# A change to a kernel

A Trainium2 kernel in raw Bass for eight cores. Each change is traced through the code before it is run; then its result is given, and at the end why.

## The inputs

From the reference program:

~~~python
D_MODEL = 1024
BATCH = 1
SEQ = 512
DEPTH = 1
HEAD_DIM = 128
GDN_HEADS = 4
GDN_QK = GDN_HEADS * HEAD_DIM
GDN_V = GDN_HEADS * HEAD_DIM
GDN_CONV = 4
GDN_CHUNK = 64
NSA_HEADS = 4
NSA_KV_GROUPS = 1
NSA_HPG = NSA_HEADS // NSA_KV_GROUPS
NSA_Q = NSA_HEADS * HEAD_DIM
NSA_KV = NSA_KV_GROUPS * HEAD_DIM
CMP_LEN = 32
CMP_STRIDE = 16
SLC_BLOCK = 64
SLC_TOPK = 16
WINDOW = 512
NSA_Q_BLOCK = 64
FORCE_SCORE = 1.0e4
MEM_LEN = 256
XA_HEADS = 4
XA_HEAD_DIM = D_MODEL // XA_HEADS
D_FF = ((8 * D_MODEL // 3 + 255) // 256) * 256
ROPE_THETA = 10000.0
LN_EPS = 1e-5
RMS_EPS = 1e-6
NEG = -1.0e30
ATTN_SCALE = HEAD_DIM ** -0.5
DN_ALPHA = (2 * DEPTH) ** 0.25
DN_BETA = (8 * DEPTH) ** -0.25
IN_SPLITS = (3 * GDN_QK, GDN_V, GDN_HEADS, GDN_HEADS, NSA_Q, 6 * NSA_KV, 3 * NSA_HEADS, D_MODEL, D_MODEL)
N_IN = sum(IN_SPLITS)
kernel_name = "hybrid_gdn_nsa_deepnorm_block"
~~~

The reference program's inputs, by name, type and shape, before any split over the cores:

~~~text
x: float32 [1, 512, 1024]
mem: float32 [1, 256, 1024]
positions: int32 [1, 512]
w_in: float32 [1, 1024, 5396]
gdn_conv_w: float32 [1, 4, 1536]
gdn_a_log: float32 [1, 4]
gdn_dt_bias: float32 [1, 4]
gdn_norm_w: float32 [1, 128]
cmp_pos_k: float32 [1, 32, 128]
cmp_pos_v: float32 [1, 32, 128]
cmp_k_w1: float32 [1, 4096, 128]
cmp_k_w2: float32 [1, 128, 128]
cmp_v_w1: float32 [1, 4096, 128]
cmp_v_w2: float32 [1, 128, 128]
w_up_gdn: float32 [1, 512, 1024]
w_up_nsa: float32 [1, 512, 1024]
w_mix_out: float32 [1, 1024, 1024]
ln1_g: float32 [1, 1024]
ln1_b: float32 [1, 1024]
xa_wq: float32 [1, 1024, 1024]
xa_wk: float32 [1, 1024, 1024]
xa_wv: float32 [1, 1024, 1024]
xa_wo: float32 [1, 1024, 1024]
ln2_g: float32 [1, 1024]
ln2_b: float32 [1, 1024]
ffn_w_gate: float32 [1, 1024, 2816]
ffn_w_up: float32 [1, 1024, 2816]
ffn_w_down: float32 [1, 2816, 1024]
ln3_g: float32 [1, 1024]
ln3_b: float32 [1, 1024]
~~~

## The kernel

This version passes the check below. Parts that the changes do not touch are left out, as marked.

~~~python
from contextlib import ExitStack
import numpy as np
import concourse.bass as bass
from concourse import mybir
F32 = mybir.dt.float32
BF16 = mybir.dt.bfloat16
F32R = mybir.dt.float32r
I32 = mybir.dt.int32
ALU = mybir.AluOpType
ACT = mybir.ActivationFunctionType
AX_X = mybir.AxisListType.X
NCORES = 8
P = 128
S, D, ML = 512, 1024, 256
T = S // NCORES
OWN = S - T
KD = D // P
R = S // P
H = 4
HD = 128
XH = 4
XD = D // XH
FF = 2816
FH = FF // 2
JF = FH // P
FB, FA = (512, 512, 384), (0, 512, 1024)
# ... lines 27 to 32 stand in the diff
GDN_CONV = 4
CMP_LEN, CMP_STRIDE = 32, 16
N_CMP = S // CMP_STRIDE - CMP_LEN // CMP_STRIDE + 1
ALPHA = 2.0 ** 0.25
COL_QG, COL_K, COL_V, COL_Z = 0, H * HD, 2 * H * HD, 3 * H * HD
COL_A = 4 * H * HD
COL_QN = COL_A + 2 * H
COL_KV6 = COL_QN + H * HD
COL_GN = COL_KV6 + 6 * HD
COL_GA = COL_GN + 3 * H
COL_GB = COL_GA + D
C_IDENT, C_UPPER, C_ONES, C_PAIR, C_LEVEL = 0, P, 2 * P, 3 * P, 4 * P
# ... lines 45 to 54 left out
C_END = C_ROWS + 8
# ... lines 56 to 69 left out
STREAM += [(name, i) for name, loads in (("upb", 2), ("upa", 2), ("mix", 4), ("xq", 4), ("xk", 4),
                                         ("xv", 4), ("xo", 4), ("ff", 3 * KD), ("down", JF)) for i in range(loads)]
PLACE = {load: n for n, load in enumerate(STREAM)}
N_RING_STREAM = PLACE["ff", 0]
NRING = 6
FRESH = {("cmp", 1): 6, ("mix", 2): 8, ("mix", 3): 7, ("xq", 1): 9, ("xq", 2): 10, ("xq", 3): 11, ("xk", 0): 12, ("xk", 1): 13,
         ("xk", 2): 14, ("xk", 3): 15, ("xv", 0): 16, ("xv", 1): 17, ("xv", 2): 18, ("xv", 3): 19, ("ff", 11): 20}
HELD = {("ff", 12): ("upa", 0)}
NSLOT = NRING + len(FRESH)
def slots_in_order():
    slot, before, oldest = [], [], 0
    for n, load in enumerate(STREAM):
# ... lines 82 to 84 left out
        elif load in HELD:
# ... lines 86 to 93 left out
    return slot, before, [slot[:n].count(slot[n]) + 1 for n in range(len(STREAM))]
SLOT, BEFORE, TURN = slots_in_order()
class Chain:
    def __init__(self, eng, sem):
        self.eng, self.sem, self.n = eng, sem, 0
    def do(self, ins):
        self.n += 1
        ins.then_inc(self.sem, 1)
    def wait(self):
        self.eng.wait_ge(self.sem, self.n)
# ... lines 104 to 110 stand in the diff
            return ctx.enter_context(nc.semaphore(name))
        KB = 1024
        base = 16512
        def reg(name, shape, at_kb, dt=F32):
            n = 4 * int(np.prod(shape[1:]))
            assert base + int(at_kb * KB) + n <= nc.sbuf_usable_end, (name, at_kb)
            return nc.alloc_sbuf_tensor_at(name, shape, dt, offset=base + int(at_kb * KB))
        cst = reg("cst", [P, C_END], 0)
        vecT = cst[:, C_VEC:C_VEC + 113]
        small = reg("small", [P, 352], 7.75)
# ... lines 121 to 123 left out
        RT, AT = 17.25, 65.25
# ... lines 125 to 132 left out
        GT = BT + 28
# ... lines 134 to 200 left out
        xn = reg("xn", [P, 512], AT + 36)
# ... lines 202 to 205 left out
        mT = reg("mT", [P, KD, ML], GT)
# ... lines 207 to 216 left out
        mN = slots[SLOT[PLACE["upa", 0]]].rearrange("p (m d) -> p m d", m=2)
        def sm(a, n):
            return small[:, a:a + n]
        dtb, alog, abg = cst[:, C_DTB:C_DTB + 4], cst[:, C_ALOG:C_ALOG + 4], sm(8, 80)
# ... lines 221 to 230 left out
        def const(c, n=P):
            return cst[:, c:c + n]
        ident, upper, ones, pair = const(C_IDENT), const(C_UPPER), const(C_ONES), const(C_PAIR)
# ... lines 234 to 236 left out
        banks = ctx.enter_context(nc.psum_tensor("banks", [P, 8, 512], F32))
        pb = [banks[:, n, :] for n in range(8)]
        x_loaded = [sem(f"x{n}_loaded") for n in range(5)]
        first_loaded, second_loaded = sem("first_loaded"), sem("second_loaded")
        slot_loaded = [sem(f"slot{n}_loaded") for n in range(NSLOT)]
        ring_used = sem("ring_used")
        cst_loaded, xown_loaded, mem_loaded, ln_rows, ln_gain, out_stored = (sem(k) for k in (
            "cst_loaded", "xown_loaded", "mem_loaded", "ln_rows", "ln_gain", "out_stored"))
        zeroed = sem("zeroed")
        g_spread, sums_made, sums_hi, sums_lo, pick_done = (sem(k) for k in (
            "g_spread", "sums_made", "sums_hi", "sums_lo", "pick_done"))
        own_cut = sem("own_cut")
        x_hi, x_lo, w_hi, w_lo, win_ps, win_out = (sem(k) for k in ("x_hi", "x_lo", "w_hi", "w_lo", "win_ps", "win_out"))
        act_chain, dve_chain = sem("act_chain"), sem("dve_chain")
        abg_loaded, abg_t, abg_tcopied, abg_ps, abg_copied = (
            sem(k) for k in ("abg_loaded", "abg_t", "abg_tcopied", "abg_ps", "abg_copied"))
        rope_arg, rope_act, rope_done = sem("rope_arg"), sem("rope_act"), sem("rope_done")
        pads_zero, conv_done, kv_silu = sem("pads_zero"), sem("conv_done"), sem("kv_silu")
        sq_done, sq_ps, ss_done = (sem(k) for k in ("sq_done", "sq_ps", "ss_done"))
        scal_dve, scal_act, g_ready, gc_ps, gc_done = (sem(k) for k in ("scal_dve", "scal_act", "g_ready", "gc_ps", "gc_done"))
        k_ps, v_tps, kn_done, vn_done = (sem(k) for k in ("k_ps", "v_tps", "kn_done", "vn_done"))
        own_out, own_turn_ps, own_turned, qn_roped = (sem(k) for k in ("own_out", "own_turn_ps", "own_turned", "qn_roped"))
        qrn_done, q_l2, qdec_done = (sem(k) for k in ("qrn_done", "q_l2", "qdec_done"))
        win_roped, blk_done, hc4_done, h_ps, h_done, kc_done, vs_ps, vs_done = (sem(k) for k in (
            "win_roped", "blk_done", "hc4_done", "h_ps", "h_done", "kc_done", "vs_ps", "vs_done"))
        gcb_ps, dmin_done, expq_done, dexp_done, dmask_done, kq_ps, attn_done, kk_ps, a2_done = (sem(k) for k in (
            "gcb_ps", "dmin_done", "expq_done", "dexp_done", "dmask_done", "kq_ps", "attn_done", "kk_ps", "a2_done"))
        a2_odd, x_odd = sem("a2_odd"), sem("x_odd")
        x_zero, diag_cut, blk_inv = sem("x_zero"), sem("diag_cut"), sem("blk_inv")
        diag_back = sem("diag_back")
        z_ps, zi_done, x_ps, xi_done, y_ps, yi_done, wt_ps, wt_done = (sem(k) for k in (
            "z_ps", "zi_done", "x_ps", "xi_done", "y_ps", "yi_done", "wt_ps", "wt_done"))
        v_ps, v_done, st_ps, st_done, o_ps, osq_done, orn_done, oa_done = (sem(k) for k in (
            "v_ps", "v_done", "st_ps", "st_done", "o_ps", "osq_done", "orn_done", "oa_done"))
# ... lines 271 to 283 stand in the diff
        def head(h, n=P):
            return slice(h * n, (h + 1) * n)
        def chunk(c):
            return slice(c * P, (c + 1) * P)
        def part(p):
            return slice(256 * p, 256 * p + 256)
        def odd(t, l):
            return t.rearrange("p (q two b) -> p q two b", two=2, b=1 << l)[:, :, 1, :]
        def even(t, l):
            return t.rearrange("p (q two b) -> p q two b", two=2, b=1 << l)[:, :, 0, :]
# ... lines 294 to 320 left out
        def _(sp):
            def load(n):
                name, i = STREAM[n]
                if BEFORE[n] is not None:
                    old, old_i = STREAM[BEFORE[n]]
                    if old == "win":
                        sp.wait_ge(w_lo, split_after(2 * old_i + 1))
                    else:
                        sp.wait_ge(ring_used, used(old, old_i))
                if name == "ff":
                    src = ffn_main[i // 3 * 2 + i % 3] if i % 3 < 2 else ffn_rest[i // 3]
                else:
                    src = ffn_down[i] if name == "down" else stream[n]
                sp.dma_start(slots[SLOT[n]][:, 0:src.shape[-1]], src).then_inc(slot_loaded[SLOT[n]], 16)
            def loads(first, end):
                for n in range(PLACE[first], PLACE[end]):
                    load(n)
            def x_part(n):
                sp.dma_start(xraw[:, X_PARTS[n]:X_PARTS[n + 1], :], xT[:, X_PARTS[n]:X_PARTS[n + 1], :]).then_inc(x_loaded[n], 16)
            def w_part(p, done):
                cols = slice(2 * P * W_PARTS[p], 2 * P * W_PARTS[p + 1])
                sp.dma_start(slots[0][:, cols], stream[0][:, cols]).then_inc(done, 16)
# ... lines 343 to 350 left out
            sp.dma_start(abg_w[:, :, :], w_abg).then_inc(abg_loaded, 16)
            load(1)
            sp.dma_start(posi[:, :], pos[0].partition_broadcast(P)).then_inc(cst_loaded, 16)
            sp.dma_start(w2s[:, :, :], w2).then_inc(cst_loaded, 16)
            sp.dma_start(cst[:, :], table).then_inc(cst_loaded, 16)
            load(2)
            loads(("q", 0), ("cmp", 1))
            sp.wait_ge(v_tps, H)
            loads(("cmp", 1), ("mix", 2))
            sp.wait_ge(win_ps, N_WIN - 1)
            load(PLACE["mix", 2])
            sp.wait_ge(kq_ps, 1)
            loads(("mix", 3), ("xq", 1))
            sp.wait_ge(z_ps, 2 * H)
            load(PLACE["xq", 1])
            sp.wait_ge(vs_ps, 2)
            load(PLACE["xq", 2])
            sp.wait_ge(qn_roped, 1)
            sp.wait_ge(kc_done, 3)
            load(PLACE["xq", 3])
            sp.wait_ge(z_ps, H * len(LEVELS))
            load(PLACE["xk", 0])
            sp.wait_ge(own_turned, 3)
            sp.wait_ge(wt_ps, H)
            load(PLACE["xk", 1])
            sp.wait_ge(st_ps, R - 1)
            load(PLACE["xk", 2])
            sp.wait_ge(v_ps, R)
            loads(("xk", 3), ("xv", 2))
# ... lines 380 to 389 stand in the diff
            loads(("ff", 12), ("down", 0))
            for j in range(JF):
                load(PLACE["down", j])
            for p in range(2):
                sp.wait_ge(ln_done, 4 + p + 1)
                sp.dma_start(out[:, part(p)], xn[:, part(p)]).then_inc(out_stored, 16)
            sp.wait_ge(out_stored, 32)
        @block.gpsimd
        def _(pool):
            for part_of_x in range(5):
# ... lines 400 to 421 left out
            pool.dma_start(mT[:, :, :], memT).then_inc(mem_loaded, 16)
            pool.wait_ge(z_ps, H * len(LEVELS))
            pool.dma_start(xown[:, :], x_own).then_inc(xown_loaded, 16)
        @block.tensor
        def _(pe):
            mm, turn = nc.tensor.matmul, nc.tensor.transpose
# ... lines 428 to 439 left out
            def window_step(n, k):
                (hi, lo), c, ps = w_buffers(n), chunk(k), tile_bank(n)
# ... lines 442 to 459 left out
            def half_load(bank, lhsT, name, i, first, last_load):
# ... lines 461 to 465 left out
                last.then_inc(ring_used, 1)
            def parted(name, w, lhsT, first, last):
                order = [(p, k) for p in range(2) for k in range(2)] if last else [(p, k) for k in range(2) for p in range(2)]
                for p, k in order:
                    for hf in range(2):
                        at = 1024 * k + 512 * hf + 256 * p
                        ins = mm(pb[PAIR[name][p]][head(hf, T), part(p)], lhsT(k), w[:, at:at + 256], start=first and k == 0,
                                 stop=last and k == 1)
                    if last and (p, k) == (0, 1):
                        ins.then_inc(half_done, 1)
                ins.then_inc(ring_used, 1)
            def wait_turned(n, p):
                pe.wait_ge(turn_done, 2 * (n - 1) + p + 1)
            def halves(bank, lhsT, name, loads):
                for i in range(loads):
                    half_load(bank, lhsT, name, i, 0, loads - 1)
            def parted_halves(lhsT, name, loads, turned=None, on_residual=False):
                for i in range(loads):
# ... lines 484 to 500 stand in the diff
                if name == "q":
                    w = ring_wait(name, i)
                    for k in range(4):
                        last = mm(pb[4][0:T + GDN_CONV - 1, :], xo[:, 4 * i + k, :], w[:, 512 * k:512 * k + 512],
                                  start=i == 0 and k == 0, stop=i == 1 and k == 3)
                    last.then_inc(ring_used, 1)
                else:
                    half_load({"zn": 5, "ga": 6, "gb": 7}[name], own, name, i, 0, 3)
            def turn_keys(h):
                pe.wait_ge(*((kv_silu, 1), (abg_copied, 3), (kn_done, 2), (kn_done, 4))[h])
# ... lines 511 to 513 left out
                for c in range(R):
                    last = turn(pb[2 + h % 2][:, chunk(c)], kvT[:, h, chunk(c)], ident)
                last.then_inc(k_ps, 1)
            def turn_values(h):
# ... lines 518 to 520 left out
                for c in range(R):
                    last = turn(pb[2 + h % 2][:, chunk(c)], kvT[:, H + h, chunk(c)], ident)
# ... lines 523 to 528 left out
            def keys_keys(h):
                pe.wait_ge(*((expq_done, 3), (expq_done, 4), (a2_done, 1), (a2_done, 2))[h])
                for c in range(R):
                    last = mm(pb[2 + h % 2][:, chunk(c)], kvT[:, h, chunk(c)], kvT[:, h, chunk(c)], start=True, stop=True)
                last.then_inc(kk_ps, 1)
            def own_turns():
                n = T + GDN_CONV - 1
                pe.wait_ge(own_out, 1)
                for h in range(H):
                    last = turn(pb[4][:, head(h)][:, 0:n], qraw[0:n, head(h)], ident[0:n, 0:n])
                last.then_inc(own_turn_ps, 1)
                pe.wait_ge(own_out, 2)
                for h in range(H):
                    last = turn(pb[5][:, head(h)], znraw[:, head(h)], ident)
                last.then_inc(own_turn_ps, 1)
            def compress(half):
                w = [ring_wait("cmp", 2 * half + n) for n in range(2)]
                for l in range(16):
                    for n in range(2):
                        g = 2 * n + l % 2
                        last = mm(pb[4][head(g, 32), 0:P], blk[:, n, 16 * half + l, :], w[n][:, chunk(l)],
                                  start=half == 0 and l < 2, stop=half == 1 and l >= 14)
                        if l == 15:
                            last.then_inc(ring_used, 1)
            pe.wait_ge(zeroed, 2)
            for _ in range(16):
# ... lines 555 to 565 left out
            for c in range(R):
                mm(pb[3][:, head(c, 20)], abgT[:, chunk(c)], groups, start=True, stop=True)
# ... lines 568 to 618 left out
            for h in range(H):
                last = mm(pb[2][:, head(h, T)], kvT[:, h, chunk(R - 1)], qn[:, h, :], start=True, stop=True)
# ... lines 621 to 627 left out
            def half_products(n, h):
                for c in range(R):
                    last = mm(pb[5][head(c % 2, T), head(2 * h + c // 2, T)], A2Todd[LEVELS[n]][:, h, c, :],
                              even(Xinv[:, h, chunk(c)], LEVELS[n]), start=True, stop=True)
                last.then_inc(z_ps, 1)
            def turn_odd(n, k, h):
                pe.wait_ge(x_odd, H * n + k + 1)
                for m in range(2):
                    last = turn(pb[h][:, chunk(m)], Xodd[:, h, 2 * m:2 * m + 2, :].rearrange("p c j -> p (c j)"), ident)
                last.then_inc(y_ps, 1)
            def merge(n, k, h):
                pe.wait_ge(yi_done, H * n + k + 1)
                pe.wait_ge(zi_done, H * n + k + 1)
                for m in range(2):
                    last = mm(pb[h][:, chunk(m)], Yodd[:, h, m, :], Zodd[:, h, m, :, :].rearrange("p g j -> p (g j)"),
                              start=True, stop=True)
                last.then_inc(x_ps, 1)
            def turn_branch_values(n):
                pe.wait_ge(own_out, 3 + n)
                for c in range(R):
                    last = turn(pb[6 + n][:, chunk(c)], nsaT[:, 2 + n, chunk(c)], ident)
# ... lines 649 to 683 left out
            for h in range(H):
                pe.wait_ge(xi_done, H + h + 1)
                for c in range(R):
                    last = turn(pb[h][:, chunk(c)], Xinv[:, h, chunk(c)], ident)
# ... lines 688 to 693 left out
            for h in range(H):
                pe.wait_ge(yi_done, 2 * H + h + 1)
                for c in range(R):
                    last = mm(pb[h][T:P, head(c, T)], A2T[:, h, c * P + T:(c + 1) * P], even(Xinv[:, h, chunk(c)], 6),
# ... lines 698 to 709 left out
            for h in range(H):
                pe.wait_ge(yi_done, 3 * H + h + 1)
                for c in range(1, R):
                    last = mm(pb[h][:, chunk(c)], kdec[:, h, chunk(c)], Yinv[:, h, chunk(c)], start=True, stop=True)
                last.then_inc(wt_ps, 1)
            def turn_probs(i):
                pe.wait_ge(s_p, i + 1)
                for k in range(R):
                    last = turn(pb[4 + i][:, chunk(k)], pn[:, i, chunk(k)], ident)
                last.then_inc(pt_ps, 1)
            def v_intra(c):
                if c >= 2:
                    pe.wait_ge(v_done, 2 * (c - 1))
                for h in range(H):
                    last = mm(pb[c % 2][:, head(h)], Yinv[:, h, chunk(c)], vnat[:, h, chunk(c)],
# ... lines 725 to 727 left out
            def branch(b, ks):
                pe.wait_ge(pt_done, 2 * b + 2)
                for k in ks:
                    last = mm(ob, vn[:, b, chunk(k)], pT[:, b, k, :], start=False, stop=(b, k) == (1, R - 1))
# ... lines 732 to 735 left out
            for c in range(R):
                if c:
                    for h in range(H):
                        if h % 2 == 0:
                            pe.wait_ge(st_done, 2 * (c - 1) + h // 2 + 1)
                        last = mm(pb[c % 2][:, head(h)], wTneg[:, h, chunk(c)], state[:, h, :], start=False,
                                  stop=h == H - 1)
                    last.then_inc(v_ps, 1)
                if c == 0:
                    pe.wait_ge(cs_p, 2)
                    for g in range(2):
                        last = turn(pb[3][0:32, chunk(g)], pc[:, g, :], ident)
# ... lines 748 to 753 left out
                if c < R - 1:
                    for h in range(H):
                        if h % 2 == 0:
                            pe.wait_ge(v_done, 2 * c + h // 2 + 1)
                        last = mm(pb[2][:, head(h)], ktail[:, h, chunk(c)], vnew[:, h, :], start=True, stop=True)
# ... lines 759 to 765 left out
                mm(pb[3][:, head(h, T)], state[:, h, :], q_dec[:, h, :], start=h == 0, stop=False)
            pe.wait_ge(v_done, 2 * R)
            for h in range(H):
                last = mm(pb[3][:, head(h, T)], vnew[:, h, :], attn[:, h, :], start=False, stop=h == H - 1)
            last.then_inc(o_ps, 1)
            branch(1, range(R)).then_inc(ob_ps, 1)
            pe.wait_ge(osq_done, 2)
            mm(pb[1][:, 0:H * T], ones, o_sq.rearrange("p h t -> p (h t)"), start=True, stop=True).then_inc(sq_ps, 1)
            open_sums("mix")
            pe.wait_ge(ob_done, 1)
# ... lines 776 to 781 stand in the diff
            def norm_rows(n, v):
                rows = slice(32 * (n - 1), 32 * (n - 1) + KD)
                for j in range(4):
                    for hf in range(2):
                        pick = ident[rows, rows][:, 4 * hf + j:4 * hf + j + 1].to_broadcast([KD, T])
                        last = mm(pb[NORM_BANKS[n - 1][v]][head(hf, T), chunk(j)], pick,
                                  cst[rows, C_NORMS + P * v:C_NORMS + P * (v + 1)], start=True, stop=True)
                last.then_inc(ln_rows, 1)
            def norm_turn(n, bank_pair):
                norm_rows(n, 0)
# ... lines 792 to 800 stand in the diff
            turn_halves((3, 7), xqH, halves_out, 1)
            def turn_qk(h):
                pe.wait_ge(qk_done, h + 1)
                for j in range(4):
                    last = turn(pb[h][:, chunk(j)], qkH[:, h, chunk(j)], ident)
                last.then_inc(qkt_ps, 1)
            def mem_scores(g):
                for k in range(KD):
                    last = mm(pb[4 + g][:, 0:ML], qkT[:, k, 2 * g:2 * g + 2, :].rearrange("p h t -> p (h t)"), mT[:, k, :],
                              start=k == 0, stop=k == KD - 1)
                last.then_inc(s_ps, 1)
            def turn_px(g):
                pe.wait_ge(s_p, 4 + g + 1)
                for m in range(2):
                    last = turn(pb[7][:, chunk(m)], px[:, g, chunk(m)], ident)
                last.then_inc(pt_ps, 1)
            def mix_memory(g, ks):
                pe.wait_ge(pt_done, 4 + g + 1)
                for k in ks:
                    for m in range(2):
                        at = (k % 2) * ML + g * P
                        last = mm(pb[k // 2][:, at:at + P], mN[:, m, chunk(k)], pxT[:, m, chunk(g)], start=m == 0, stop=m == 1)
                    if g == 1 and k % 2:
                        last.then_inc(pm_ps, 1)
# ... lines 825 to 830 stand in the diff
            pe.wait_ge(qkt_done, 2)
            mem_scores(0)
            turn_qk(3)
# ... lines 834 to 840 stand in the diff
            mix_memory(0, range(4, KD))
            mix_memory(1, range(KD))
            for n in range(4):
                w = ring_wait("xv", n)
                pe.wait_ge(pm_done, n + 1)
                order = [(c, k) for c in range(2) for k in range(2)] if n == 3 else [(c, k) for k in range(2) for c in range(2)]
                for c, k in order:
                    i = 2 * n + k
                    for hf in range(2):
                        h = 2 * hf + c
                        last = mm(pb[PAIR["xv"][c]][head(hf, T), part(c)], pmT[:, i, head(h, T)],
                                  w[:, 1024 * k + XD * h:1024 * k + XD * h + XD], start=i == 0, stop=i == KD - 1)
                    if n == 3 and (c, k) == (0, 1):
                        last.then_inc(half_done, 1)
                last.then_inc(ring_used, 1)
            turn_halves((0, 1), yH, halves_out, 2)
            pe.wait_ge(residual_put, 4)
# ... lines 858 to 860 left out
            for k in range(KD):
                x = xnT[:, k % 4, k // 4, :]
                for i in range(3):
                    if 3 * k + i in (0, 2):
                        wait_turned(TURN_N2, (3 * k + i) // 2)
                    w = ring_wait("ff", 3 * k + i)
# ... lines 867 to 876 left out
                    last.then_inc(ring_used, 1)
            for i in range(3):
                pe.wait_ge(ff_done, i + 1)
                for j in range(4 * i, min(4 * i + 4, JF)):
                    last = turn(pb[HT_BANK[i]][:, chunk(j % 4)], hH[:, chunk(j)], ident)
                last.then_inc(ht_ps, 1)
            pe.wait_ge(residual_put, 6)
# ... lines 884 to 890 left out
        def _(act):
            ch = Chain(act, act_chain)
            act.wait_ge(zeroed, 2)
            act.activation(warm, zeros[:, 0:1], ACT.Copy)
            def w_high(n):
# ... lines 896 to 901 left out
                act.activation(w_buffers(n)[0], tile_weights(n), ACT.Copy).then_inc(w_hi, 1)
            def first_high(p):
                act.wait_ge((first_loaded, second_loaded, slot_loaded[0])[p], 16)
                raw, hi, _ = first_weights(p)
                act.activation(hi, raw, ACT.Copy).then_inc(w_hi, 1)
            def tile_out(n):
                act.wait_ge(win_ps, n + 1)
                if n < 2 * H:
# ... lines 910 to 912 left out
                    act.activation(pads[:, n % 4, 16:16 + S], tile_bank(n), ACT.Copy).then_inc(win_out, 1)
                else:
                    act.activation(nsaT[:, NSA_AT[n - 2 * H], :], tile_bank(n), ACT.Copy).then_inc(win_out, 1)
# ... lines 916 to 918 left out
            for k in range(KD):
# ... lines 920 to 922 left out
                act.activation(xh[:, k, :], xraw[:, k, :], ACT.Copy).then_inc(x_hi, 1)
# ... lines 924 to 928 left out
            act.activation(abgT[:, :], pb[2], ACT.Copy).then_inc(abg_tcopied, 1)
# ... lines 930 to 932 left out
            act.activation(pick_r[:, :, :], cst[:, C_ROWS + 4:C_ROWS + 8].unsqueeze(2).to_broadcast([P, H, P]), ACT.Copy)\
# ... lines 934 to 950 left out
            def key_squares(h):
# ... lines 952 to 954 left out
                for c in range(R):
                    u = c * H + h
                    last = act.activation(squared[:, c, :], pb[2 + h % 2][:, chunk(c)], ACT.Square, accum_out=ss[:, u:u + 1])
# ... lines 958 to 964 left out
            act.activation(sums_r[:, :], sums.rearrange("p c i -> p (c i)"), ACT.Copy).then_inc(sums_hi, 1)
# ... lines 966 to 976 left out
            act.wait_ge(ring_used, used("q", 1))
            act.activation(qraw[0:T + GDN_CONV - 1, :], pb[4][0:T + GDN_CONV - 1, :], ACT.Copy).then_inc(own_out, 1)
            act.wait_ge(ring_used, used("zn", 3))
            act.activation(znraw[:, :], pb[5], ACT.Copy).then_inc(own_out, 1)
# ... lines 981 to 983 left out
            act.activation(qrT, pb[4].rearrange("p (h t) -> p h t", h=H)[:, :, 0:T + GDN_CONV - 1], ACT.Copy).then_inc(own_turned, 1)
            act.wait_ge(own_turn_ps, 2)
            act.activation(znT, pb[5].rearrange("p (h t) -> p h t", h=H), ACT.Copy).then_inc(own_turned, 1)
# ... lines 987 to 1007 left out
            for a in range(2):
                out_piece, in_piece = diag_pieces(a)
                act.activation(out_piece, in_piece, ACT.Copy).then_inc(diag_cut, 1)
# ... lines 1011 to 1013 left out
            for a in range(2):
                out_piece, in_piece = inverse_pieces(a)
                act.activation(out_piece, in_piece, ACT.Copy).then_inc(blk_inv, 1)
            act.wait_ge(ring_used, used("cmp", 3))
            act.activation(hc4[:, :], pb[4][:, 0:P], ACT.Copy).then_inc(hc4_done, 1)
            tile_out(13)
            def odd_turned(n, k, h):
                act.wait_ge(y_ps, H * n + k + 1)
                act.activation(Yodd[:, h, :, :].rearrange("p n i -> p (n i)"), pb[h][:, 0:2 * P], ACT.Copy).then_inc(yi_done, 1)
            for h in range(H):
                odd_turned(0, h, h)
            act.wait_ge(ring_used, used("ga", 3))
            act.activation(gA[:, :], pb[6], ACT.Sigmoid).then_inc(own_out, 1)
            act.wait_ge(ring_used, used("gb", 3))
            act.activation(gB[:, :], pb[7], ACT.Sigmoid).then_inc(own_out, 1)
            act.activation(zT[:, :, :], znT[:, :, 0:T], ACT.Silu).then_inc(own_turned, 1)
            def branch_values(n):
                act.wait_ge(vs_ps, n + 1)
                act.activation(vn[:, n, :], pb[6 + n], ACT.Copy).then_inc(vs_done, 1)
# ... lines 1033 to 1039 left out
            for h in range(H):
                act.wait_ge(y_ps, 2 * H + h + 1)
                act.activation(Yinv[:, h, :], pb[h], ACT.Copy).then_inc(yi_done, 1)
# ... lines 1043 to 1054 left out
            for h in range(H):
                act.wait_ge(wt_ps, h + 1)
                act.activation(wTneg[:, h, P:S], pb[h][:, P:S], ACT.Copy, scale=-1.0).then_inc(wt_done, 1)
            score_exp(3)
            def probs_turned(i):
                act.wait_ge(pt_ps, i + 1)
                act.activation(pT[:, i // 2, :, chunk(i % 2)], pb[4 + i].rearrange("p (k q) -> p k q", k=R), ACT.Copy)\
                   .then_inc(pt_done, 1)
            act.wait_ge(ct_ps, 1)
            act.activation(pcT[:, :], pb[3][0:32, 0:2 * P], ACT.Copy).then_inc(ct_done, 1)
# ... lines 1065 to 1069 left out
            act.activation(oT[:, :, :], o3, ACT.Copy).then_inc(osq_done, 1)
            act.activation(o_sq[:, :, :], o3, ACT.Square).then_inc(osq_done, 1)
            act.wait_ge(ob_ps, 1)
            act.activation(obT[:, :, :], pb[4][:, 0:2 * P].rearrange("p (h t) -> p h t", h=H), ACT.Copy).then_inc(ob_done, 1)
            act.wait_ge(sq_ps, 2)
            act.activation(o_sq[:, :, :], pb[1][:, 0:H * T].rearrange("p (h t) -> p h t", h=H), ACT.Sqrt,
                           scale=1.0 / HD, bias=eps_rms).then_inc(orn_done, 1)
            def residual(name, old):
                for p in range(2):
                    act.activation(pb[PAIR[name][p]][:, part(p)], old[:, part(p)], ACT.Copy, scale=ALPHA).then_inc(residual_put, 1)
            def turned(n, tile, bank_pair):
                for p in range(2):
                    act.wait_ge(turn_ps, 2 * (n - 1) + p + 1)
# ... lines 1083 to 1091 stand in the diff
                act.activation(gain_rows[:, :], pb[NORM_BANKS[n - 1][0]], ACT.Copy).then_inc(ln_gain, 1)
                act.wait_ge(ln_var, n)
# ... lines 1094 to 1099 stand in the diff
                        act.wait_ge(half_done, PART_OF[name])
                    else:
                        act.wait_ge(ring_used, used(name, 3))
                    act.activation(tile[:, part(p)], pb[PAIR[name][p]][:, part(p)], ACT.Copy).then_inc(halves_out, 1)
            parts_out("xq", xqH)
            turned(TURN_Q, xqT, (3, 7))
            qk5 = qkT.rearrange("p (f j) h t -> p j f h t", f=2)
            def qk_out(h):
                act.wait_ge(ring_used, used("xk", h))
                act.activation(qkH[:, h, :], pb[4 + h], ACT.Copy).then_inc(qk_done, 1)
            def qk_turned(h):
                act.wait_ge(qkt_ps, h + 1)
                act.activation(qk5[:, :, :, h, :], pb[h].rearrange("p (j f t) -> p j f t", j=4, f=2),
                               ACT.Copy).then_inc(qkt_done, 1)
            for h in range(XH):
                qk_out(h)
                if h:
                    qk_turned(h - 1)
            qk_turned(XH - 1)
            for g in range(2):
                act.wait_ge(s_max, 4 + g + 1)
                act.activation(px[:, g, :], pb[4 + g][:, 0:ML], ACT.Exp, bias=xst[:, g:g + 1], scale=XD ** -0.5,
                               accum_out=xst[:, 2 + g:3 + g]).then_inc(s_exp, 1)
                act.wait_ge(pt_ps, 4 + g + 1)
# ... lines 1124 to 1137 stand in the diff
                act.activation(silu_t[:, FA[b]:FA[b] + FB[b]], pb[FF_BANK[0][b]][:, 0:FB[b]], ACT.Silu).then_inc(ff_silu, 1)
            for i in range(3):
                act.wait_ge(ht_ps, i + 1)
                n = min(4, JF - 4 * i)
                act.activation(hT[:, 4 * i:4 * i + n, :, :].rearrange("p j f t -> p (j f t)"), pb[HT_BANK[i]][:, 0:n * P],
                               ACT.Copy).then_inc(ht_done, 1)
            std(3)
        @block.vector
        def _(dve):
            ch = Chain(dve, dve_chain)
# ... lines 1148 to 1227 left out
            dve.tensor_tensor(sums[:, :, :], pb[2][:, P:2 * P].unsqueeze(1).to_broadcast([P, R, P]),
                              cst[:, C_ROWS:C_ROWS + R].unsqueeze(2).to_broadcast([P, R, P]), ALU.mult).then_inc(sums_made, 1)
# ... lines 1230 to 1262 left out
            def decay_min(h):
                dve.wait_ge(gcb_ps, h + 1)
                for c in range(R):
                    u = c * H + h
                    last = dve.tensor_scalar(decay[:, h, chunk(c)], pb[2 + h % 2][:, chunk(c)], gcgl[:, u:u + 1], 0.0,
# ... lines 1268 to 1298 left out
            def matrices(h):
                dve.wait_ge(dmask_done, h + 1)
                dve.wait_ge(kk_ps, h + 1)
                for c in range(R):
                    u = c * H + h
                    last = dve.scalar_tensor_tensor(out=A2T[:, h, chunk(c)], in0=pb[2 + h % 2][:, chunk(c)],
                                                    scalar=beta[:, u:u + 1], in1=decay[:, h, chunk(c)], op0=ALU.mult, op1=ALU.mult)
# ... lines 1306 to 1315 left out
            def inverse_of_blocks():
                half_of = [cst[:, C_HALF + n:C_HALF + n + 1] for n in range(4)]
# ... lines 1318 to 1379 left out
            dve.wait_ge(ring_used, used("cmp", 3))
# ... lines 1381 to 1410 left out
            def spread(n, h):
                dve.wait_ge(z_ps, H * n + H)
                dve.tensor_tensor(Zodd[:, h, :, :, :],
                                  pb[5][:, chunk(h)].rearrange("p (n j) -> p n j", n=2).unsqueeze(2).to_broadcast([P, 2, 2, T]),
# ... lines 1415 to 1461 left out
            for c in range(R):
# ... lines 1463 to 1465 left out
                for p in range(2):
                    two = slice(2 * p, 2 * p + 2)
                    dve.tensor_tensor(vnew[:, two, :], pb[c % 2][:, part(p)].rearrange("p (h d) -> p h d", h=2),
                                      beta[:, c * H + 2 * p:c * H + 2 * p + 2].unsqueeze(2).to_broadcast([P, 2, HD]),
                                      ALU.mult).then_inc(v_done, 1)
                if c < R - 1:
                    probs(c + 1)
                    dve.wait_ge(st_ps, c + 1)
                    for p in range(2):
                        two = slice(2 * p, 2 * p + 2)
                        ps = pb[2][:, part(p)].rearrange("p (h d) -> p h d", h=2)
# ... lines 1477 to 1484 left out
            dve.wait_ge(orn_done, 1)
# ... lines 1486 to 1491 left out
            dve.wait_ge(ring_used, used("upb", 1))
            dve.wait_ge(own_out, 4)
            ch.link(dve.tensor_tensor(yH[:, :], gB[:, :], pb[5], ALU.mult))
            for p in range(2):
                if p == 0:
                    dve.wait_ge(half_done, PART_OF["upa"])
                else:
                    dve.wait_ge(ring_used, used("upa", 1))
                ch.link(dve.tensor_tensor(gA[:, part(p)], gA[:, part(p)], pb[PAIR["upa"][p]][:, part(p)], ALU.mult))
                dve.tensor_tensor(yH[:, part(p)], yH[:, part(p)], gA[:, part(p)], ALU.add).then_inc(y_done, 1)
            def norm(n, name, last_load):
                gain, shift = gain_rows[:, :], pb[NORM_BANKS[n - 1][1]]
                rows = [pb[PAIR[name][p]][:, part(p)] for p in range(2)]
                dve.wait_ge(half_done, PART_OF[name])
                ch.do(dve.bn_stats(lnst[:, 0:6], rows[0]))
                dve.wait_ge(ring_used, used(name, last_load))
# ... lines 1508 to 1518 left out
                def centred(p):
                    ch.do(dve.scalar_tensor_tensor(out=xn[:, part(p)], in0=rows[p], scalar=lnpm[:, 0:1], in1=gain[:, part(p)],
                                                   op0=ALU.subtract, op1=ALU.mult))
                def scaled(p):
                    dve.scalar_tensor_tensor(out=xn[:, part(p)], in0=xn[:, part(p)], scalar=lnrs, in1=shift[:, part(p)],
                                             op0=ALU.mult, op1=ALU.add).then_inc(ln_done, 1)
                centred(0)
                if n == 3:
                    centred(1)
                dve.wait_ge(ln_std, n)
                ch.do(dve.reciprocal(lnrs, lnsd))
                dve.wait_ge(ln_rows, 2 * n)
                ch.wait()
                scaled(0)
                if n < 3:
                    centred(1)
# ... lines 1535 to 1540 stand in the diff
                dve.tensor_scalar(xst[:, g:g + 1], xst[:, 6 + g:7 + g], -XD ** -0.5, None, ALU.mult).then_inc(s_max, 1)
                dve.wait_ge(s_exp, 4 + g + 1)
                ch.link(dve.reciprocal(xst[:, 4 + g:5 + g], xst[:, 2 + g:3 + g]))
                dve.tensor_scalar(px[:, g, :], px[:, g, :], xst[:, 4 + g:5 + g], None, ALU.mult).then_inc(s_p, 1)
            for i in range(4):
                dve.wait_ge(pm_ps, i + 1)
                dve.tensor_copy(pmT[:, 2 * i:2 * i + 2, :].rearrange("p k q -> p (k q)"), pb[i]).then_inc(pm_done, 1)
            norm(2, "xo", 3)
            for b in range(3):
                dve.wait_ge(ring_used, used("ff", 3 * KD - 2 + b // 2))
# ... lines 1551 to 1554 left out
def constant_table(core, vecs, dt_bias, a_log, norms):
# ... lines 1556 to 1558 left out
    for v, a in enumerate(norms):
        rows, at = 32 * (v // 2), C_NORMS + P * (v % 2)
        t[rows:rows + KD, at:at + P] = a.reshape(KD, P)
# ... lines 1562 to 1568 left out
    half = np.arange(P) % 2
    for n in range(2):
        t[:, C_HALF + n], t[:, C_HALF + 2 + n] = half == n, -1.0 * (half == n)
# ... lines 1572 to 1574 left out
    before = S - (core + 1) * T
# ... lines 1576 to 1585 left out
    half = P // 2
    inv = np.float32(10000.0) ** (-np.arange(half, dtype=np.float32) / np.float32(half))
    t[:, C_INVF] = np.concatenate([inv, inv])
    t[:, C_SGN] = np.where(np.arange(P) < half, 1.0, -1.0)
    t[:, C_EPSQ], t[:, C_EPSRMS], t[:, C_EPSLN] = RMS_EPS * P, RMS_EPS, LN_EPS
    return t
def in_halves(a):
    return np.ascontiguousarray(np.concatenate([a[:, :D // 2], a[:, D // 2:]], axis=0))
def weight_stream(w_in, cmp_k_w1, cmp_v_w1, w_up_gdn, w_up_nsa, w_mix_out, xa_wq, xa_wk, xa_wv, xa_wo):
    def rows(w):
        k = w.shape[0] // P
        return w.reshape(k // 2, 2, P, D).transpose(0, 2, 1, 3).reshape(k // 2, P, 2 * D)
    kv6 = w_in[:, COL_KV6:COL_KV6 + 6 * HD].reshape(D, 6, HD)[:, [0, 1, 2, 4, 3, 5]].reshape(D, 6 * HD)
    window = np.concatenate([w_in[:, COL_K:COL_V + H * HD], kv6], axis=1)
    window = window.reshape(KD, P, N_WIN // 2, 2, P).transpose(2, 1, 3, 0, 4)
    by_chunk = window[0][:, ::-1].transpose(0, 2, 1, 3).reshape(P, 2 * D)
    window = window.reshape(N_WIN // 2, P, 2 * D)
    window[0] = by_chunk
    q = w_in[:, 0:H * HD].reshape(2, 4, P, 512).transpose(0, 2, 1, 3).reshape(2, P, 2048)
    zn = np.concatenate([w_in[:, COL_Z:COL_Z + H * HD], w_in[:, COL_QN:COL_QN + H * HD]], axis=1)
    cmp = np.stack([cmp_k_w1, cmp_v_w1]).reshape(2, 2, 16, P, P).transpose(1, 0, 3, 2, 4).reshape(4, P, 2048)
    loads = {"win": window, "q": q, "zn": rows(zn), "ga": rows(w_in[:, COL_GA:COL_GA + D]),
             "gb": rows(w_in[:, COL_GB:COL_GB + D]), "cmp": cmp, "upb": rows(w_up_nsa), "upa": rows(w_up_gdn),
             "mix": rows(w_mix_out), "xq": rows(xa_wq), "xk": rows(xa_wk.T), "xv": rows(xa_wv), "xo": rows(xa_wo)}
    return np.ascontiguousarray(np.stack([loads[name][i] for name, i in STREAM[:N_RING_STREAM]]))
def kernel(x, mem, positions, w_in, gdn_conv_w, gdn_a_log, gdn_dt_bias, gdn_norm_w, cmp_pos_k, cmp_pos_v,
# ... lines 1612 to 1615 left out
    x, mem, positions, w_in = (np.asarray(a) for a in (x, mem, positions, w_in))
    w = w_in[0]
    stream = weight_stream(w, *(np.asarray(a)[0] for a in (cmp_k_w1, cmp_v_w1, w_up_gdn, w_up_nsa, w_mix_out, xa_wq, xa_wk,
                                                           xa_wv, xa_wo)))
    gate, up, down = (np.asarray(a)[0] for a in (ffn_w_gate, ffn_w_up, ffn_w_down))
    halves = [a.reshape(KD, P, 2, FH) for a in (gate, up)]
    wide = np.stack([a[..., 0:1024].reshape(KD, P, 2, 2, 512).transpose(0, 1, 3, 2, 4) for a in halves], axis=1)
    ffn_main = np.ascontiguousarray(wide.reshape(2 * KD, P, 2048))
    ffn_rest = np.ascontiguousarray(np.stack([a[..., 1024:] for a in halves], axis=2).reshape(KD, P, 4 * FB[2]))
    ffn_down = np.ascontiguousarray(down.reshape(2, JF, P, D).transpose(1, 2, 0, 3).reshape(JF, P, 2 * D))
    logits = np.concatenate([w[:, COL_A:COL_A + 2 * H], w[:, COL_GN:COL_GN + 3 * H]], axis=1)
    norms = [np.asarray(a)[0] for a in (ln1_g, ln1_b, ln2_g, ln2_b, ln3_g, ln3_b)]
    shared = {
        "w_abg": np.ascontiguousarray(np.pad(logits, ((0, 0), (0, 12))).reshape(KD, P, 32).transpose(1, 0, 2)),
# ... lines 1630 to 1636 stand in the diff
    in_maps = []
    for core in range(NCORES):
        end = (core + 1) * T
        window = np.zeros((S, D), x.dtype)
        window[S - end:] = x[0, :end]
        places = np.zeros((1, S), positions.dtype)
        places[:, S - end:] = positions[:, :end]
        in_maps.append({
# ... lines 1645 to 1651 stand in the diff
    out = nc.dram_tensor("out", (P, D // 2), F32, kind="ExternalOutput").ap()
    build(nc, *args, out)
    res = run_bass_kernel_spmd(nc, in_maps, core_ids=list(range(NCORES)))
    rows = []
    for core in range(NCORES):
        o = res.results[core]["out"]
        rows.append(np.concatenate([o[:T], o[T:]], axis=1))
    return np.concatenate(rows, axis=0)[None]
~~~

## The check

Each version is built for the chip and then run in the instruction-level simulator with its race detector on. The run must end, and the outputs must be finite and agree with the reference within bounds. A version can fail by a data race, a semaphore race, a deadlock, NaN or inf, wrong values, a read of memory that it has not written, or a refusal by the build. The simulator fills memory that was never written with NaN and refuses most reads of bytes that still belong to an earlier tile. The race detector takes semaphore waits and drains, with what follows from them, as order. Queue order serves between TensorE's matmuls and transposes, except in the row-tile case below; on another engine it does not order a compute instruction's write after an earlier compute instruction's read, whatever the distance. It also counts as data races, when nothing orders them, two engines on one PSUM bank and 32-partition quadrant, reads included; two matmuls from different row tiles of one tiling mode into one bank and quadrant; and two Pool instructions in which different Q7 cores both read or both write the same 16 partitions, the cores being counted from each operand's start partition. A wait on an engine's compute instruction covers its earlier compute instructions. Most reads of SBUF or PSUM bytes last written under another tensor's name are refused, padding included.

## Change 1, to the kernel above

~~~diff
--- before.py
+++ after.py
@@ -27,6 +27,7 @@
 FF_BANK, HT_BANK = ((3, 4, 5), (0, 1, 2)), (3, 0, 1)
 NORM_BANKS, STAT_BANK = ((2, 3), (4, 7), (2, 3)), (6, 2, 0)
 PAIR = {"upa": (6, 2), "mix": (0, 7), "xq": (2, 0), "xv": (7, 4), "xo": (6, 5), "down": (7, 6)}
+MEMORY_ORDER = ((0, 0), (1, 0), (0, 1), (1, 1))
 PART_OF = {name: n + 1 for n, name in enumerate(("upa", "mix", "xq", "xv", "xo", "down"))}
 NEG = -1.0e30
 LN_EPS, RMS_EPS = 1e-5, 1e-6
@@ -104,7 +105,7 @@
     def link(self, ins):
         self.do(ins)
         self.wait()
-def build(nc, xT, x_own, pos, w_abg, stream, ffn_main, ffn_rest, ffn_down, w2, memT, mem, table, out):
+def build(nc, xT, x_own, pos, w_abg, stream, ffn_main, ffn_rest, ffn_down, w2, memT, table, out):
     ctx = ExitStack()
     with ctx:
         def sem(name):
@@ -271,13 +272,13 @@
         cs_ps, cs_sub, cs_exp, cs_p, ct_ps, ct_done = (sem(k) for k in ("cs_ps", "cs_sub", "cs_exp", "cs_p", "ct_ps", "ct_done"))
         s_ps, s_masked, s_max, s_exp, s_p, pt_ps, pt_done, ob_ps, ob_done = (sem(k) for k in (
             "s_ps", "s_masked", "s_max", "s_exp", "s_p", "pt_ps", "pt_done", "ob_ps", "ob_done"))
-        y_done, sums_open, residual_put = (sem(k) for k in ("y_done", "sums_open", "residual_put"))
+        y_done, aside_ps, residual_put = (sem(k) for k in ("y_done", "aside_ps", "residual_put"))
         turn_ps, turn_done = sem("turn_ps"), sem("turn_done")
         TURN_Y, TURN_N1, TURN_Q, TURN_O, TURN_N2 = 1, 2, 3, 4, 5
         ln_stat, ln_ps, ln_var, ln_std, ln_done = (sem(k) for k in ("ln_stat", "ln_ps", "ln_var", "ln_std", "ln_done"))
         halves_out, qk_done, qkt_ps, qkt_done = (sem(k) for k in ("halves_out", "qk_done", "qkt_ps", "qkt_done"))
         pm_ps, pm_done = sem("pm_ps"), sem("pm_done")
-        memory_rows, half_done = sem("memory_rows"), sem("half_done")
+        memory_turned, half_done = sem("memory_turned"), sem("half_done")
         ff_silu, ff_done, ht_ps, ht_done = (sem(k) for k in ("ff_silu", "ff_done", "ht_ps", "ht_done"))
         def used(name, i):
             return sum(load[0] != "win" for load in STREAM[:PLACE[name, i] + 1])
@@ -380,10 +381,7 @@
             sp.wait_ge(pt_ps, 4)
             load(PLACE["xv", 2])
             sp.wait_ge(ob_ps, 1)
-            loads(("xv", 3), ("ff", 0))
-            sp.wait_ge(ring_used, used("upa", 0))
-            sp.dma_start(mN, mem).then_inc(memory_rows, 16)
-            loads(("ff", 0), ("ff", 11))
+            loads(("xv", 3), ("ff", 11))
             sp.wait_ge(s_ps, 6)
             load(PLACE["ff", 11])
             sp.wait_ge(pm_ps, 4)
@@ -484,17 +482,24 @@
                     if turned and i < 2:
                         wait_turned(turned, i)
                     parted(name, ring_wait(name, i), lambda k: lhsT(2 * i + k), i == 0 and not on_residual, i == loads - 1)
+            def turn_memory(batch, outs):
+                m, half = MEMORY_ORDER[batch]
+                for j in range(4):
+                    last = turn(outs[j], mT[:, 4 * half + j, chunk(m)], ident)
+                last.then_inc(aside_ps, 1)
             def open_sums(name):
                 for p in range(2):
                     last = mm(pb[PAIR[name][p]][:, part(p)], zero_b[:, 0:1].to_broadcast([P, P]),
                               zero_b[:, 0:1].to_broadcast([P, 256]), start=True, stop=False)
-                last.then_inc(sums_open, 1)
+                last.then_inc(aside_ps, 1)
+            def turn_half(bank_pair, src, ready, n, p):
+                pe.wait_ge(ready, 2 * (n - 1) + p + 1)
+                for j in range(2):
+                    last = turn(pb[bank_pair[p]][:, chunk(j)], src[:, chunk(2 * p + j)], ident)
+                last.then_inc(turn_ps, 1)
             def turn_halves(bank_pair, src, ready, n):
                 for p in range(2):
-                    pe.wait_ge(ready, 2 * (n - 1) + p + 1)
-                    for j in range(2):
-                        last = turn(pb[bank_pair[p]][:, chunk(j)], src[:, chunk(2 * p + j)], ident)
-                    last.then_inc(turn_ps, 1)
+                    turn_half(bank_pair, src, ready, n, p)
             def own(k):
                 return xo[:, k, GDN_CONV - 1:]
             def own_load(name, i):
@@ -776,6 +781,9 @@
             halves(5, lambda h: obT[:, h, :], "upb", 2)
             pe.wait_ge(oa_done, 1)
             parted_halves(lambda h: oT[:, h, :], "upa", 2)
+            pe.wait_ge(mem_loaded, 16)
+            pe.wait_ge(orn_done, 1)
+            turn_memory(0, [pb[1][:, chunk(j)] for j in range(4)])
             turn_halves((3, 4), yH, y_done, 1)
             pe.wait_ge(residual_put, 2)
             parted_halves(lambda k: yT[:, k % 4, k // 4, :], "mix", 4, turned=TURN_Y, on_residual=True)
@@ -792,9 +800,16 @@
                 pe.wait_ge(ln_stat, n)
                 mm(pb[STAT_BANK[n - 1]][:, 0:2], pair, lnag, start=True, stop=True).then_inc(ln_ps, 1)
                 norm_rows(n, 1)
-                if n < 3:
-                    for _ in range(3 - n):
-                        mm(pb[bank_pair[0]][:, 0:256], ident, cst[:, 0:256], start=True, stop=True)
+                if n == 1:
+                    pe.wait_ge(turn_done, 2)
+                    turn_memory(1, [pb[4][:, chunk(j)] for j in range(4)])
+                    pe.wait_ge(memory_turned, 1)
+                    turn_memory(2, [pb[b][:, 256 + P * j:384 + P * j] for b in bank_pair for j in range(2)])
+                    turn_half(bank_pair, xn, ln_done, n, 0)
+                    turn_memory(3, [pb[6][:, chunk(j)] for j in range(4)])
+                    turn_half(bank_pair, xn, ln_done, n, 1)
+                elif n == 2:
+                    mm(pb[bank_pair[0]][:, 0:256], ident, cst[:, 0:256], start=True, stop=True)
                     turn_halves(bank_pair, xn, ln_done, n)
             norm_turn(1, (1, 5))
             parted_halves(lambda k: xnT[:, k % 4, k // 4, :], "xq", 4, turned=TURN_N1)
@@ -825,6 +840,8 @@
             for h in range(XH):
                 if h < 2:
                     wait_turned(TURN_Q, h)
+                if h == 0:
+                    pe.wait_ge(memory_turned, 5)
                 half_load(4 + h, lambda k: xqT[:, k % 4, k // 4, :], "xk", h, h, h)
                 if h:
                     turn_qk(h - 1)
@@ -834,7 +851,6 @@
             pe.wait_ge(qkt_done, 4)
             mem_scores(1)
             turn_px(0)
-            pe.wait_ge(memory_rows, 16)
             mix_memory(0, range(4))
             turn_px(1)
             open_sums("xo")
@@ -1083,9 +1099,12 @@
                     act.activation(tile[:, 2 * p:2 * p + 2, :, :].rearrange("p j f t -> p (j f t)"),
                                    pb[bank_pair[p]][:, 0:256], ACT.Copy).then_inc(turn_done, 1)
             act.wait_ge(xown_loaded, 16)
-            act.wait_ge(sums_open, 1)
+            act.wait_ge(aside_ps, 1)
             residual("mix", xown)
             turned(TURN_Y, yT, (3, 4))
+            act.wait_ge(aside_ps, 2)
+            act.wait_ge(ring_used, used("upa", 0))
+            act.activation(mN[:, 0, 0:512], pb[1], ACT.Copy).then_inc(memory_turned, 1)
             def std(n):
                 act.activation(warm, eps_ln, ACT.Sqrt)
                 act.wait_ge(ln_rows, 2 * n - 1)
@@ -1094,6 +1113,9 @@
                 act.activation(lnsd, lnd, ACT.Sqrt, bias=eps_ln).then_inc(ln_std, 1)
             std(1)
             turned(TURN_N1, xnT, (1, 5))
+            act.wait_ge(aside_ps, 4)
+            for p in range(2):
+                act.activation(mN[:, 0, 512 + 256 * p:768 + 256 * p], pb[(1, 5)[p]][:, part(1)], ACT.Copy).then_inc(memory_turned, 1)
             def parts_out(name, tile):
                 for p in range(2):
                     if p == 0:
@@ -1124,14 +1146,14 @@
                 act.activation(pxT[:, :, chunk(g)], pb[7][:, 0:ML].rearrange("p (m q) -> p m q", m=2),
                                ACT.Copy).then_inc(pt_done, 1)
             act.wait_ge(ln_done, 2)
-            act.wait_ge(sums_open, 2)
+            act.wait_ge(aside_ps, 6)
             residual("xo", xn)
             parts_out("xv", yH)
             turned(TURN_O, yT, (0, 1))
             std(2)
             turned(TURN_N2, xnT, (3, 2))
             act.wait_ge(ln_done, 4)
-            act.wait_ge(sums_open, 3)
+            act.wait_ge(aside_ps, 7)
             residual("down", xn)
             for b in range(3):
                 act.wait_ge(ring_used, used("ff", 3 * KD - 3 + b // 2 * 2))
@@ -1535,6 +1557,10 @@
                     ch.wait()
                 scaled(1)
             norm(1, "mix", 3)
+            dve.wait_ge(aside_ps, 3)
+            dve.tensor_copy(mN[:, 1, 0:512], pb[4]).then_inc(memory_turned, 1)
+            dve.wait_ge(aside_ps, 5)
+            dve.tensor_copy(mN[:, 1, 512:1024], pb[6]).then_inc(memory_turned, 1)
             for g in range(2):
                 dve.wait_ge(s_ps, 4 + g + 1)
                 ch.link(dve.tensor_reduce(xst[:, 6 + g:7 + g], pb[4 + g][:, 0:ML], AX_X, ALU.max))
@@ -1630,7 +1656,6 @@
         "stream": stream, "ffn_main": ffn_main, "ffn_rest": ffn_rest, "ffn_down": ffn_down,
         "w2": np.ascontiguousarray(np.stack([np.asarray(cmp_k_w2)[0], np.asarray(cmp_v_w2)[0]], axis=1)),
         "memT": np.ascontiguousarray(mem[0].T.reshape(KD, P, ML).transpose(1, 0, 2)),
-        "mem": np.ascontiguousarray(mem[0].reshape(2, P, D).transpose(1, 0, 2)),
     }
     vecs = np.concatenate([np.asarray(gdn_conv_w)[0].reshape(-1, P), np.asarray(cmp_pos_k)[0], np.asarray(cmp_pos_v)[0],
                            np.asarray(gdn_norm_w)], axis=0)
@@ -1645,7 +1670,7 @@
             "xT": np.ascontiguousarray(window.T.reshape(KD, P, S).transpose(1, 0, 2)),
             "x_own": in_halves(x[0, end - T:end]), "pos": places, **shared, "table": constant_table(core, vecs, np.asarray(gdn_dt_bias), np.asarray(gdn_a_log), norms)})
     nc = bacc.Bacc("TRN2", target_bir_lowering=False, num_devices=NCORES)
-    names = ("xT", "x_own", "pos", "w_abg", "stream", "ffn_main", "ffn_rest", "ffn_down", "w2", "memT", "mem",
+    names = ("xT", "x_own", "pos", "w_abg", "stream", "ffn_main", "ffn_rest", "ffn_down", "w2", "memT",
              "table")
     args = [nc.dram_tensor(n, in_maps[0][n].shape, mybir.dt.from_np(in_maps[0][n].dtype), kind="ExternalInput").ap()
             for n in names]
~~~

### Trace

1. The hunks, in order.
 - `MEMORY_ORDER` adds four (m, half) pairs.
 - `build` loses its `mem` argument.
 - `sums_open` becomes `aside_ps`, and `memory_rows` becomes `memory_turned`.
 - SP loses the DMA into `mN` and its wait on `used("upa", 0)`.
 - PE gains `turn_memory`, and `turn_half` is split out of `turn_halves`.
 - PE runs batch 0 into bank 1 before the `yH` turns.
 - `norm_turn(1, (1, 5))` loses two dummy matmuls. It gains batch 1 (bank 4), batch 2 (upper halves of banks 1 and 5) and batch 3 (bank 6).
 - PE waits `memory_turned` 5 at xk `h == 0` and drops its wait on `memory_rows`.
 - ACT copies batches 0 and 2 to `mN[:, 0]`, and its `aside_ps` waits become 1, 2, 4, 6, 7.
 - DVE copies batches 1 and 3 to `mN[:, 1]`.
 - The host drops `"mem"` from the map and from `names`.

2. Data layout. The host gives `mT[p, k, r] = mem[r, 128k+p]`. `turn(outs[j], mT[:, 4 * half + j, chunk(m)], ident)` gives out[r, p] = mem[128m+r, 128(4·half+j)+p]. The old `mN[p, m, d]` was mem[128m+p, d].
 - Batch 0 is (0,0), columns 0–511 of m=0, and ACT writes `mN[:, 0, 0:512]`.
 - Batch 1 is (1,0), and DVE writes `mN[:, 1, 0:512]`.
 - Batch 2 is (0,1). Its outs are bank 1 at 256 and 384, then bank 5 at 256 and 384. ACT writes `512 + 256 * p` from `part(1)`, which is 512–767 from bank 1 and 768–1023 from bank 5.
 - Batch 3 is (1,1), and goes to `mN[:, 1, 512:1024]`.
 All 2048 columns are covered once, in the right places. `mT` is F32 by the default of `reg`. Each output batch is at most 2 KiB per bank.

3. Count of `aside_ps`, raised by PE only. `open_sums("mix")` gives 1, batch 0 gives 2, batches 1, 2, 3 give 3, 4, 5, `open_sums("xo")` gives 6. The third, for "down", is in left-out lines and gives 7, matching the old `sums_open` 3. ACT waits 1, 2, 4, 6, 7 and DVE waits 3, 5. Each matches its producer.

4. Count of `memory_turned`: ACT raises it once and then twice, DVE twice, total 5. Could DVE's first increment meet PE's wait for 1, leaving ACT's read of bank 1 open? DVE's copy follows `norm(1, "mix", 3)`, which contains `dve.wait_ge(ln_std, n)`. ACT raises `ln_std` inside `std(1)`, issued after the batch 0 copy, and a wait on an engine's compute instruction covers its earlier compute instructions. So ACT's copy always supplies the first count. ACT's later two need `aside_ps` 4, which PE gives only past that wait. The wait for 5 needs all increments. No semaphore race here.

5. Bank 1, batch 0. Earlier users: `v_ps` sums for odd c, read by DVE and covered by `pe.wait_ge(v_done, 2 * R)`, and the squares `pb[1][:, 0:H * T]`, read by ACT's Sqrt that raises `orn_done`. PE waits `orn_done` 1 immediately before. Bank 1 is not one of the open "mix" banks (0, 7), so a start flag there clears no open group's bits. Closed.

6. Bank 4, batch 1. The last content is the `yH` turn p=1, read by ACT's `turned(TURN_Y, yT, (3, 4))`, which leaves `turn_done` at 2. PE waits for 2 first. The norm 1 rows lie in banks 2 and 3. DVE reads bank 4 after `aside_ps` 3. The next PE write is xk h=0, behind `memory_turned` 5.

7. Banks 1 and 5, batch 2.
 - Bank 1 was read by ACT's batch 0 copy, and `pe.wait_ge(memory_turned, 1)` covers it.
 - Bank 5 held "upb", read by DVE in the `yH` product before `y_done`, which the `yH` turns waited for.
 - PE then writes `pb[1][:, 0:256]` by `turn_half`, with no reader active: ACT's first read of bank 1 in this stage waits `turn_ps` 3, after both writes.
 - While ACT reads bank 1, PE writes bank 6 and then bank 5. ACT touches bank 5 only after `turn_ps` 4, when batch 2 and the turn p=1 are both done.
 - ACT then reads the two upper halves. PE's next work uses banks 2 and 0 (xq), then 3 and 7 (`xqH` turns). xk h=0 waits for 5 before bank 4, and bank 5 at h=1 and bank 1 in `turn_qk(1)` come later.
 - A start flag clears only bits, and the lower and upper columns are plain transposes with no accumulation.
 Closed.

8. Bank 6, batch 3. It held the statistics pair `pb[6][:, 0:2]` from `STAT_BANK[0]`. The reader stands in left-out lines, but the variance must exist before `ln_std`, and `scaled(0)` follows that. PE writes batch 3 after `turn_half(..., 0)` waited `ln_done` 1, so the statistics have been consumed. "upa" in bank 6 was read by DVE before `y_done` 1. DVE's copy waits `aside_ps` 5, and the next PE write is xk h=2, behind the wait for 5.

9. Destination `mN`, the slot of `("upa", 0)`. ACT waits `used("upa", 0)`. DVE's `aside_ps` 3 follows the upa matmuls on PE, whose completion order is program order by the Trainium skill's TensorE page. The upa DMA precedes those matmuls through the ring wait. The slot was already reserved for the memory rows: `HELD = {("ff", 12): ("upa", 0)}`, and SP issues ff 12 after `pm_ps` 4, the last read of `mN`. Readers in `mix_memory` come on PE after the wait for 5. The tensor is still the slot, so its name does not change.

10. Source `mT`. PE waits `mem_loaded` 16 before batch 0; one Pool DMA supplies the 16. That DMA is issued ahead of Pool's wait on all level z products, which PE passed long before. It lives until `mem_scores`, and ff 11 waits `s_ps` 6. Reading it earlier disturbs nothing.

11. Deadlock. PE batch 0 depends on ACT's Sqrt, which waits `sq_ps` 2, raised earlier by PE. ACT reaches `aside_ps` 2 after `turned(TURN_Y)`, and PE issues the `yH` turns after batch 0 with only `y_done` needed. PE's wait for `memory_turned` 1 is met by ACT before `std(1)`. The `norm_rows(1, 1)` call precedes it, so DVE has `ln_rows` 2. ACT's `turned(TURN_N1)` needs `ln_done` 1 and 2 through PE, and DVE raises both before its wait on `aside_ps`. DVE's 3 and 5 need no DVE copy first. PE's wait for 5 needs ACT past `turned(TURN_N1)` and DVE past its two copies; both are free of later PE work. No cycle.

12. Removed parts. The two dummy matmuls of n=1 fed nothing. The n=2 branch keeps one dummy, the old `3 - n`. SP's lost wait guarded only the old DMA; each ff load except 11 and 12, which follow the waits for `s_ps` 6 and `pm_ps` 4, takes its own `ring_used` wait from `BEFORE`. `names` ends memT, table, and `build(nc, *args, out)` adds out after them, as in `build`'s own list, so arguments line up. The `pair` matmul and norm rows of n=1 go to banks 6, 2 and 3. Only bank 6 is shared with a new transpose, and both use all 128 rows, so no row tiles conflict.

13. Weighing. No fault was found. The riskiest access is batch 2's write to bank 1, still read by ACT for batch 0, with a two-engine semaphore guarding it. `pe.wait_ge(memory_turned, 1)` together with DVE's `ln_std` wait closes it. The unseen remainder is the reader of bank 6 and the call for "down". The forecast is that the version passes.

Verdict before the run: it passes the check (chance of passing: 88 in 100).

### Result

The version passed the check. It also gave the right result on a Trainium2 chip.

## Why change 1 passed

A near version failed with a data race:

~~~text
PsumBankConflict: PSUM bank conflict (core 0): DVE READ(banks) and the earlier PE WRITE(banks) both use PSUM bank 1, partitions 0-31, and nothing orders them: the earlier instruction is PE instruction #863 and engine DVE is only synchronized with PE instructions through #861.
Prior Instruction I-1470 :  PE Matmult out=[dt.float32@banks_set+640:[[4096, 128], [1, 128]]] in=[dt.float32@cst_49_set:[[1950, 128], [1, 128]], dt.float32@xn_133_set+128:[[512, 128], [1, 128]]] start_tensor_calc=True stop_tensor_calc=True is_transpose=True tile_size=(128, 128) tile_position=(0, 0)  update:S[turn_ps]++1
[cut]
~~~

From that version to this one:

~~~diff
--- before.py
+++ after.py
@@ -841,5 +841,6 @@
                 if h < 2:
                     wait_turned(TURN_Q, h)
-                pe.wait_ge(memory_turned, (2, 4, 5, 5)[h])
+                if h == 0:
+                    pe.wait_ge(memory_turned, 5)
                 half_load(4 + h, lambda k: xqT[:, k % 4, k // 4, :], "xk", h, h, h)
                 if h:
@@ -1113,4 +1114,7 @@
             std(1)
             turned(TURN_N1, xnT, (1, 5))
+            act.wait_ge(aside_ps, 4)
+            for p in range(2):
+                act.activation(mN[:, 0, 512 + 256 * p:768 + 256 * p], pb[(1, 5)[p]][:, part(1)], ACT.Copy).then_inc(memory_turned, 1)
             def parts_out(name, tile):
                 for p in range(2):
@@ -1556,7 +1560,4 @@
             dve.wait_ge(aside_ps, 3)
             dve.tensor_copy(mN[:, 1, 0:512], pb[4]).then_inc(memory_turned, 1)
-            dve.wait_ge(aside_ps, 4)
-            for p in range(2):
-                dve.tensor_copy(mN[:, 0, 512 + 256 * p:768 + 256 * p], pb[(1, 5)[p]][:, part(1)]).then_inc(memory_turned, 1)
             dve.wait_ge(aside_ps, 5)
             dve.tensor_copy(mN[:, 1, 512:1024], pb[6]).then_inc(memory_turned, 1)
~~~

The easiest place to break is bank 1. Batch 2 leaves its results in `part(1)` of banks 1 and 5, and PE then writes `part(0)` of bank 1 through `turn_half(bank_pair, xn, ln_done, n, 0)` and of bank 5 through `turn_half(bank_pair, xn, ln_done, n, 1)`, with no wait for a reader of the upper halves.

In the near version DVE copied `pb[(1, 5)[p]][:, part(1)]` after `dve.wait_ge(aside_ps, 4)`. That wait covers batch 2 only. The message shows it: DVE is synchronized with PE through #861, and #863 is the transpose of `xn` into element 640 (bank 1, second chunk), carrying `turn_ps`. The columns are disjoint, but the bank and quadrant are the same. The PSUM skill page and the checker's stated rule both call that a conflict.

Here ACT makes the copies after `turned(TURN_N1, xnT, (1, 5))`, whose `act.wait_ge(turn_ps, 2 * (n - 1) + p + 1)` reaches 3 and 4. Both pairs of `xn` transposes are then complete. PE next writes bank 5 at xk `h == 1` and bank 1 in `turn_qk(1)`, both behind `pe.wait_ge(memory_turned, 5)`. The other new read of bank 1, ACT's batch 0 copy, is held off batch 2 by `pe.wait_ge(memory_turned, 1)`.

The trace in hindsight. The forecast was right. Step 7 decided it: it placed ACT's upper-half reads after `turn_ps` 3 and 4 and found the next writes of banks 1 and 5 behind the wait for 5. Step 13 named another access of bank 1 as riskiest; the near run points to the upper-half copies, which step 7 had closed. Steps 3 ("down"), 8 (reader of the statistics), 9 (slot assignment) and 10 (no other write of `mT`) rested partly on left-out lines. The pass supports them in the simulator, and the stated chip run gave the right result.

To carry over. When a PSUM bank is filled in two halves for different readers, check that each reader waits for every PE write to that bank and quadrant that does not itself wait for the reader, not just its own half, that the next PE write waits for the reader, and that readers on two engines are ordered against each other too.
